# A change to a kernel

A Trainium2 kernel in raw Bass. Each change is traced through the code before it is run; then its result is given, and at the end why.

## The inputs

From the reference program:

~~~python
D_MODEL = 1024
BATCH = 1
SEQ = 256
DEPTH = 2
MEM_LEN = 256
EPS = 1e-6
SB_HEADS = 8
SB_HEAD_DIM = 64
SB_WIDTH = SB_HEADS * SB_HEAD_DIM
SB_BLOCK = 128
GLA_HEADS = 4
GLA_DK = 64
GLA_DV = 128
GLA_KW = GLA_HEADS * GLA_DK
GLA_VW = GLA_HEADS * GLA_DV
GLA_GATE_RANK = 16
GLA_GATE_TAU = 16.0
GLA_CHUNK = 64
CA_HEADS = 4
CA_HEAD_DIM = 128
CA_WIDTH = CA_HEADS * CA_HEAD_DIM
N_BRANCH = 3
IN_SPLITS = (SB_WIDTH, SB_WIDTH, SB_WIDTH, GLA_KW, GLA_KW, GLA_VW, GLA_GATE_RANK, GLA_VW, CA_WIDTH, N_BRANCH * D_MODEL)
IN_WIDTH = 3 * SB_WIDTH + 2 * GLA_KW + 2 * GLA_VW + GLA_GATE_RANK + CA_WIDTH + N_BRANCH * D_MODEL
D_FF = 2816
N_EXPERTS = 8
TOP_K = 2
D_FF_EXPERT = 3584
N_DENSE = (DEPTH + 1) // 2
N_MOE = DEPTH // 2
kernel_name = 'hybrid_sb_gla_memxattn_moe_trunk'
_drawn_inputs = setup_inputs
def setup_inputs(seed: int = 0) -> dict:
    key = jax.random.key(seed)
    ks = jax.random.split(key, 24)
    f32 = jnp.float32
    L = DEPTH
    def nrm(k, shape, fan_in):
        return jax.random.normal(k, shape, f32) * (fan_in ** -0.5)
    def gain(k, shape):
        return 1.0 + 0.1 * jax.random.normal(k, shape, f32)
    return {
        'x': jax.random.normal(ks[0], (BATCH, SEQ, D_MODEL), f32),
        'mem': jax.random.normal(ks[1], (BATCH, MEM_LEN, D_MODEL), f32),
        'mix_norm_g': gain(ks[2], (L, D_MODEL)),
        'w_in': nrm(ks[3], (L, D_MODEL, IN_WIDTH), D_MODEL),
        'sb_q_g': gain(ks[4], (L, SB_HEAD_DIM)),
        'sb_k_g': gain(ks[5], (L, SB_HEAD_DIM)),
        'gla_a_up': nrm(ks[6], (L, GLA_GATE_RANK, GLA_KW), GLA_GATE_RANK),
        'gla_a_b': 0.1 * jax.random.normal(ks[7], (L, GLA_KW), f32),
        'gla_o_g': gain(ks[8], (L, GLA_DV)),
        'ca_q_g': gain(ks[9], (L, CA_HEAD_DIM)),
        'ca_k_g': gain(ks[10], (L, CA_HEAD_DIM)),
        'mem_norm_g': gain(ks[11], (L, D_MODEL)),
        'w_mem_kv': nrm(ks[12], (L, D_MODEL, 2 * CA_WIDTH), D_MODEL),
        'w_br_sb': nrm(ks[13], (L, SB_WIDTH, D_MODEL), SB_WIDTH),
        'w_br_gla': nrm(ks[14], (L, GLA_VW, D_MODEL), GLA_VW),
        'w_br_ca': nrm(ks[15], (L, CA_WIDTH, D_MODEL), CA_WIDTH),
        'w_out': nrm(ks[16], (L, D_MODEL, D_MODEL), D_MODEL),
        'ffn_norm_g': gain(ks[17], (L, D_MODEL)),
        'ff_w_gate_up': nrm(ks[18], (N_DENSE, D_MODEL, 2 * D_FF), D_MODEL),
        'ff_w_down': nrm(ks[19], (N_DENSE, D_FF, D_MODEL), D_FF),
        'moe_w_router': nrm(ks[20], (N_MOE, D_MODEL, N_EXPERTS), D_MODEL),
        'moe_w_gate_up': nrm(ks[21], (N_MOE, N_EXPERTS, D_MODEL, 2 * D_FF_EXPERT), D_MODEL),
        'moe_w_down': nrm(ks[22], (N_MOE, N_EXPERTS, D_FF_EXPERT, D_MODEL), D_FF_EXPERT),
    }
def setup_inputs(seed=0):
    import zlib
    import numpy as np
    out = dict(_drawn_inputs(seed))
    spreads = {}
    factors = {'ca_q_g': 2.844}
    for name, (base, spread) in spreads.items():
        noise = np.random.default_rng([zlib.crc32(name.encode()), seed]).standard_normal(out[name].shape)
        drawn = base * np.exp(spread * noise) if base else spread * noise
        out[name] = __import__('jax').numpy.asarray(drawn.astype(out[name].dtype))
    for name, factor in factors.items():
        out[name] = (out[name] * factor).astype(out[name].dtype)
    return out
~~~

## The kernel

This version passes the check below. Parts that the changes do not touch are left out, as marked.

~~~python
from contextlib import ExitStack
import concourse.bass as bass
from concourse import mybir
F32 = mybir.dt.float32
F32R = mybir.dt.float32r
I32 = mybir.dt.int32
U32 = mybir.dt.uint32
ALU = mybir.AluOpType
ACT = mybir.ActivationFunctionType
AX = mybir.AxisListType
P = 128
SEQ, DM, MEM = 256, 1024, 256
# ... lines 13 to 16 left out
BW = 512
# ... lines 18 to 21 left out
D_FF, EXPERTS, D_EXP = 2816, 8, 3584
C_SBQ, C_SBK, C_SBV, C_GQK, C_GV = 0, BW, 2 * BW, 3 * BW, 4 * BW
C_GA = C_GV + GLA_HEADS * GLA_DV
C_GR = C_GA + GATE_RANK
C_CAQ = C_GR + GLA_HEADS * GLA_DV
# ... lines 27 to 33 stand in the diff
EXP_SLAB = 2048
EXP_RAW, LOAD = 21, 3
FIRST_RAW = EXP_RAW + 1
TRIPLES = (6, 0, 1, 2, 3, 4, 5)
PLACES = [LOAD * t + n for t in TRIPLES for n in range(LOAD)] + [EXP_RAW]
# ... lines 39 to 42 left out
STEP = [(c, min(DM, D_EXP - c)) for c in range(0, D_EXP, DM)]
STEPS = len(STEP)
GU = [KT * 2 * w // EXP_SLAB for _, w in STEP]
DN = [w // P * DM // EXP_SLAB for _, w in STEP]
EXP_SLABS = sum(GU) + sum(DN)
SINGLE_SLOTS = 2
SINGLE = SINGLE_SLOTS * EXP_SLABS
END = EXP_SLABS - 2 * LOAD
HT = DM // P
LANE, LANES = 32, 4
PAIR, HALVES = 2 * LANE, 2
# ... lines 54 to 59 stand in the diff
def column(n):
    return slice(n, n + 1) if type(n) is int else bass.ds(n, 1)
def is_first(i):
    return type(i) is int and i == 0
WIDE_BLOCKS, FEW_BLOCKS = 3, 2
CAP, FEW = WIDE_BLOCKS * LANE, FEW_BLOCKS * LANE
# ... lines 66 to 69 left out
SLOTS = EXPERTS + OVER
# ... lines 71 to 73 left out
class Product:
    def __init__(self, name, layer, kind, lhs, slabs, width, banks, taker):
# ... lines 76 to 84 left out
        self.set_groups(sizes, {i for i, k in enumerate(sizes) if k > 1})
# ... lines 86 to 88 left out
def product_table(w_in, w_mem_kv, w_br, w_out, ff_gu, ff_down):
# ... lines 90 to 94 left out
        p.before = [q for q in table if q.banks & banks][-3:]
# ... lines 96 to 100 left out
    def cols(name, layer, w, c, width, lhs, taker, pair=None):
# ... lines 102 to 110 left out
        add(name, layer, "cols", lhs, slabs, width, pairs[pair], taker)
# ... lines 112 to 114 left out
    for l in range(LAYERS):
        cols("mem_k", l, w_mem_kv[l], 0, BW, "xt0", "act")
        for name, c in (("sb_q", C_SBQ), ("sb_k", C_SBK), ("sb_v", C_SBV)):
            cols(name, l, w_in[l], c, BW, "xt1", "act")
        cols("mem_v", l, w_mem_kv[l], BW, BW, "xt0", "act")
        for name, c, width in (("gla_qk", C_GQK, BW), ("ca_q", C_CAQ, BW), ("gla_v", C_GV, BW),
                               ("gla_a", C_GA, GATE_RANK), ("gla_r", C_GR, BW)):
            cols(name, l, w_in[l], c, width, "xt1", "act")
        for b in range(BRANCHES):
            for h in range(2):
                cols(f"gate{h}", l, w_in[l], C_GATE + b * DM + h * BW, BW, "xt1", "act")
            rows(f"branch{b}", l, w_br[b][l], 0, 4, f"ot{b % 2}", four)
        rows("out", l, w_out[l], 0, KT, "xt0", four)
        if l == 0:
            for part in FF_PARTS:
                for c, width in part:
                    cols("ff_gate", l, ff_gu, c, width, "xt0", "act", 0)
                    cols("ff_up", l, ff_gu, D_FF + c, width, "xt0", "dve", 1)
# ... lines 133 to 135 left out
def trunk(nc, x_in, mem_in, mix_norm_g, w_in, sb_q_g, sb_k_g, gla_a_up, gla_a_b, gla_o_g, ca_q_g,
          ca_k_g, mem_norm_g, w_mem_kv, w_br_sb, w_br_gla, w_br_ca, w_out, ffn_norm_g, ff_gate_up,
          ff_down, moe_router, moe_slabs, out):
    table = product_table(w_in, w_mem_kv, (w_br_sb, w_br_gla, w_br_ca), w_out, ff_gate_up[0],
                          ff_down[0])
    flat = [s for p in table for s in p.slabs]
    PRE = len(flat)
# ... lines 143 to 145 left out
    with ExitStack() as ctx:
        def sb(name, shape, dt=F32):
            return ctx.enter_context(nc.sbuf_tensor(name, shape, dt))
        def sem(name):
            return ctx.enter_context(nc.semaphore(name))
# ... lines 151 to 155 left out
        half = sb("half", [P, 16])
# ... lines 157 to 195 left out
        exp_raw = sb("exp_raw", [P, EXP_RAW, EXP_SLAB])
        yf = sb("yf", [P, 2, WIDE_BLOCKS * OUT], F32R)
        hs = sb("hs", [P, WIDE_BLOCKS * STEP[0][1] // LANES])
# ... lines 199 to 207 left out
        exp_slots = [exp_raw[:, n, :] for n in range(EXP_RAW)] + [exp_extra[:, :]]
        route_x = exp_raw[:, 19, :].rearrange("p (t k c) -> p t k c", t=NT, k=KT)
# ... lines 210 to 255 left out
        before, excess, start_at = sm(464, E), sm(472, E), sm(480, E)
# ... lines 257 to 261 left out
        ps = ctx.enter_context(nc.psum_tensor("ps", [P, 4 * BW], F32))
        raw_ready = [sem(f"raw_ready{i}") for i in range(RAW)]
        hi_ready, lo_ready, slab_used = sem("hi_ready"), sem("lo_ready"), sem("slab_used")
        taken = {"act": sem("act_took"), "dve": sem("dve_took"), "rows": sem("tile_took")}
        tile_done, left_done = sem("tile_done"), sem("left_done")
        side_ready, side_free = sem("side_ready"), sem("side_free")
        first_tile = [sem("mem_tile0_loaded"), sem("mem_tile1_loaded")]
        mem_saved, mem_back = sem("mem_saved"), sem("mem_back")
        mem_rows_loaded = sem("mem_rows_loaded")
        mem_rows_turned, mem_gain_ready = sem("mem_rows_turned"), sem("mem_gain_ready")
        x_loaded, gain_loaded, gains_loaded = (sem(n) for n in (
            "x_loaded", "gain_loaded", "gains_loaded"))
        consts = sem("consts")
        norm_sq, norm_ms, norm_rs, norm_done = (sem(f"norm_{n}") for n in ("sq", "ms", "rs", "done"))
        turn_ready, turn_hi, turn_lo = sem("turn_ready"), sem("turn_hi"), sem("turn_lo")
        head_ms, head_rs, head_scaled, head_done = (sem(f"head_{n}") for n in (
            "ms", "rs", "scaled", "done"))
        sb_sp, sb_uu, sb_um, sb_min, sb_exp, sb_wm, sb_hi, sb_tri, sb_u_hi, sb_u_lo = (
            sem(f"sb_{n}") for n in ("softplus", "u", "u_masked", "arg", "weight", "weight_masked",
                                     "hi", "tri", "u_hi", "u_lo"))
        gla_lg, gla_la, gla_exp, gla_dec, gla_sc, gla_zero, gla_mask, gla_state, \
            gla_o, gla_scaled, gla_hi = (sem(f"gla_{n}") for n in (
                "lg", "la", "exp", "dec", "scores", "zero", "masked", "states", "o",
                "scaled", "hi"))
        ca_max, ca_exp, ca_scaled, ca_pt, ca_ptv, ca_hi = (sem(f"ca_{n}") for n in (
            "max", "exp", "scaled", "pT_act", "pT_dve", "hi"))
        branch_lo = sem("branch_lo")
        merge_step = sem("merge_step")
        ff_h, ff_hi, ff_lo = (sem(f"ff_{n}") for n in ("h", "hi", "lo"))
        act_step, dve_step, pool_step = sem("act_step"), sem("dve_step"), sem("pool_step")
        r_const, r_assign, r_gap, r_wd, r_table = (sem(f"route_{n}") for n in (
            "consts", "assigned", "gap", "weights", "table"))
        route_loaded, route_h, route_turned, route_act, route_dve, route_logit, route_pos, \
            route_count = (sem(f"route_{n}") for n in (
                "w_loaded", "h", "turned", "x_act", "x_dve", "logits", "positions", "counts"))
        sel_ready, route_sum, route_folded = sem("sel_ready"), sem("route_sum"), sem("route_folded")
        route_part, route_copied = sem("route_parts"), sem("route_copied")
        gathered, x_ready, pos_ready, selt_turned, selt_ready = (sem(n) for n in (
# ... lines 300 to 306 stand in the diff
        more_ready = [sem(f"more_ready{i}") for i in range(EXP_RAW // LOAD)]
        end_ready = [sem(f"end_ready{i}") for i in range(EXP_SLABS - END)]
        last_half_ready = sem("last_half_ready")
        def load_ready(i, j):
            rounds = EXP_SLABS // EXP_RAW
# ... lines 312 to 314 left out
            each = sum(n < END for n in range(j % EXP_RAW, EXP_SLABS, EXP_RAW))
            return i * (16 * each) + 16 * (known + j // EXP_RAW + 1 - each * len(BLOCKS_AT))
        def place(i, j):
            n = i * EXP_SLABS + j if type(i) is int else SINGLE
            return PLACES[(n + TURN) % FIRST_RAW if n < SINGLE else j % EXP_RAW]
# ... lines 320 to 325 stand in the diff
            elif j % LOAD == 0:
                pe.wait_ge(more_ready[j % EXP_RAW // LOAD], load_ready(i, j))
        def token_banks(i, blocks):
            return [range(b, min(b + (1 if is_first(i) else 2), blocks))
                    for b in range(0, blocks, 1 if is_first(i) else 2)]
        def token_column(i, b):
            if is_first(i):
                return (b + 1) * BW
            return DM + (BW if type(i) is int and i == 1 else 0) + b * OUT
        def banks_before(i):
            known = min(i, len(BLOCKS_AT)) if type(i) is int else len(BLOCKS_AT)
            return sum(len(token_banks(n, b)) for n, b in enumerate(BLOCKS_AT[:known])) + (i - known)
# ... lines 338 to 347 left out
        def hidden_rows(s, blocks, pairs):
            w = lanes_wide(s)
            if pairs:
                return hs[:, 0:blocks * w].rearrange("p (k b c) -> p b k c", b=blocks, c=LANE)
            return hs[:, 0:blocks * w].rearrange("p (b c) -> p b c", c=w)
        def paired(i):
            return not is_first(i)
        def half_rows(a, h):
            return a[h * PAIR:(h + 1) * PAIR]
        def lane(a, g):
            return a[g * LANE:(g + 1) * LANE]
        def raw_slot(j):
            return w_raw[:, j % RAW, :]
        def raw_columns(s):
            dst = raw_slot(s)[:, 0:sizes[s]]
            if len(flat[s].shape) == 3:
                return dst.rearrange("p (k n) -> p k n", k=flat[s].shape[1])
            return dst
# ... lines 366 to 413 left out
        def split_slabs(p, splits_until, side, take, edge):
            for g, group in enumerate(p.groups):
# ... lines 416 to 449 left out
        LEFT, RIGHT = slice(0, BW), slice(BW, DM)
        LEFT_K, RIGHT_K = slice(0, KT // 2), slice(KT // 2, KT)
        start_x = [a[:, :, :].rearrange("p t c -> p (t c)") for a in (tok, sq)]
        gain_columns = pa[:, 3 * BW:3 * BW + LAYERS * KT]
        def gain_halves(s):
            for p in table:
                if p.name in ("mem_k", "mem_v") and p.first <= s < p.end:
                    per = SLAB // p.width
                    k = p.layer * KT + (s - p.first) * per
                    return [(slice(n * p.width, (n + 1) * p.width), mem_gain[:, k + n:k + n + 1])
                            for n in range(per)]
            return []
        def turned_half(t, half):
            return ps[:, t * DM:(t + 1) * DM][:, half].rearrange("p (k t) -> p k t", t=P)
# ... lines 464 to 477 left out
        def hidden_tile(p):
            c = [q for q in table if q.name == "ff_up"].index(p)
            part = [x for x in FF_PARTS if FF_BLOCKS[c] in x][0]
            return (FF_BLOCKS[c][0] - part[0][0]) // P
# ... lines 482 to 487 stand in the diff
            last_gate = [p for p in table if p.name == "gate1"][-1]
            def after_last(*turn):
                return max(s + 1 for s in range(PRE - RAW, PRE) if s % RAW in turn)
            def first_slabs():
                for j in (21, 0, 1, 2, 3, 4, 20, 5, 6, 7, 17, 18, 8, 9, 10, 13, 11, 14, 12, 15, 16, 19):
# ... lines 493 to 498 left out
                    elif j == 20:
                        sp.wait_ge(slab_used, branch1.end)
                    elif j == 5:
                        sp.wait_ge(branch_lo, BRANCHES + 3)
                    elif j == 17:
                        sp.wait_ge(slab_used, last_gate.end)
# ... lines 505 to 510 left out
                    elif j == 13:
                        sp.wait_ge(slab_used, after_last(3, 4))
                    elif j == 11:
                        sp.wait_ge(lo_ready, after_last(4))
                        sp.wait_ge(slab_used, after_last(0))
                    elif j == 14:
                        sp.wait_ge(slab_used, after_last(0, 1))
                    elif j == 12:
                        sp.wait_ge(slab_used, after_last(1, 2))
                    elif j == 15:
                        sp.wait_ge(slab_used, after_last(2, 3))
                    elif j == 16:
                        sp.wait_ge(slab_used, after_last(4))
# ... lines 524 to 526 left out
                    n = (PLACES.index(j) - TURN) % FIRST_RAW
                    sp.dma_start(exp_slots[j], moe_slabs[0, n // LOAD, :, n % LOAD, :])\
                        .then_inc(first_ready[n], 16)
                    yield
            def single_slabs(e, i, js):
                for j in js:
                    sp.wait_ge(slab_used, i * EXP_SLABS + (PRE + j + 1 - FIRST_RAW))
# ... lines 534 to 539 stand in the diff
                    sp.wait_ge(slab_used, i * EXP_SLABS + (PRE + j + LOAD - EXP_RAW))
                    n, at = j % EXP_RAW, place(i, j)
                    sp.dma_start(exp_raw[:, at:at + LOAD, :].rearrange("p a n -> p (a n)"),
                                 moe_slabs[bass.ds(e, 1), j // LOAD]
                                 .rearrange("e p a n -> (e p) (a n)"))\
                        .then_inc(more_ready[n // LOAD], 16)
                for j in range(end, EXP_SLABS):
                    sp.wait_ge(slab_used, i * EXP_SLABS + (PRE + j + 1 - EXP_RAW))
                    src = moe_slabs[bass.ds(e, 1), j // LOAD, :, j % LOAD, :].rearrange("e p n -> (e p) n")
                    dst = exp_slots[place(i, j)]
                    if j < EXP_SLABS - 1:
                        sp.dma_start(dst, src).then_inc(end_ready[j - END], 16)
                        continue
                    sp.dma_start(dst[:, 0:DM], src[:, 0:DM]).then_inc(end_ready[j - END], 16)
# ... lines 554 to 560 stand in the diff
                    sp.dma_start(mem_turned[:, :], mem_parts).then_inc(mem_saved, 16)
                if s == last_down.first + RAW:
                    sp.wait_ge(slab_used, last_up.end)
                    sp.dma_start(mem_parts, mem_turned[:, :]).then_inc(mem_back, 16)
                if s == 8 * RAW:
                    sp.dma_start(route_w[:, :, :], moe_router[0].rearrange("(k p) n -> p k n", p=P))\
                        .then_inc(route_loaded, 16)
                    with nc.allow_non_contiguous_dma(reason="1024 numbers, once"):
# ... lines 569 to 575 stand in the diff
                sp.dma_start(raw_columns(s), src).then_inc(raw_ready[s % RAW], 16)
                for _ in range(EARLY.get(PRE - s, 0)):
                    next(first)
            for _ in first:
                pass
            single_slabs(0, 0, range(FIRST_RAW, EXP_SLABS))
# ... lines 582 to 588 stand in the diff
            with sp.Fori(len(BLOCKS_AT), slots) as i:
                e = sp.value_load(slot_i[0:1, bass.ds(i + 1, 1)], min_val=0, max_val=EXPERTS - 1)
                expert_slabs(e, i)
            for n in range(2 * NT):
                t, half = n // 2, (LEFT, RIGHT)[n % 2]
                sp.wait_ge(last_added, n + 1)
                sp.dma_start(result[:, t, half], xs[:, t, half]).then_inc(stored, 16)
            sp.wait_ge(stored, 2 * NT * 16)
        @block.gpsimd
        def _(pool):
# ... lines 599 to 610 left out
            def start():
                link(pool.memset(half[:, :], -0.5))
# ... lines 613 to 617 left out
                pool.wait_ge(raw_ready[1], 16)
                load_gain(0)
            def mixer_gains(l):
                for i, (g, n) in enumerate(((sb_q_g, SB_DH), (sb_k_g, SB_DH), (gla_o_g, GLA_DV),
# ... lines 622 to 648 left out
            def inverse_root(rstd=nrstd):
                nonlocal norms
                for t in range(NT):
                    norms += 1
                    pool.wait_ge(norm_ms, norms)
                    pool.tensor_tensor(rstd[:, t:t + 1], nms[:, t:t + 1], half[:, 0:1], ALU.pow)\
# ... lines 655 to 776 left out
            for n, r in enumerate(RANK_OF_SLOT):
# ... lines 778 to 784 left out
        def _(act):
# ... lines 786 to 791 left out
            def split(s):
                act.wait_ge(raw_ready[s % RAW], 16 * (s // RAW + 1))
                if s >= SPLIT:
                    act.wait_ge(slab_used, s - SPLIT + 1)
                n = sizes[s]
                dst, raw = w_hi[:, s % SPLIT, 0:n], raw_slot(s)[:, 0:n]
                for cols, scale in gain_halves(s):
                    if s == 0:
                        act.wait_ge(mem_gain_ready, 1)
                    ins = act.activation(dst[:, cols], raw[:, cols], ACT.Copy, scale=scale)
# ... lines 802 to 806 left out
                act.activation(dst, raw, ACT.Copy).then_inc(hi_ready, 1)
            done = 0
            def splits_until(n):
                nonlocal done
                while done < min(n, PRE):
# ... lines 812 to 829 left out
            def turned(dst, banks, t):
                nonlocal turns
                turns += 1
                act.wait_ge(turn_ready, turns)
                act.activation(dst[:, 0, :, t * P:(t + 1) * P],
                               banks[:, t * DM:(t + 1) * DM].rearrange("p (k t) -> p k t", k=KT),
                               ACT.Copy).then_inc(turn_hi, 1)
# ... lines 837 to 844 stand in the diff
                splits_until(2)
            def x_norm(l):
                if l == 0:
                    splits_until(3)
# ... lines 849 to 872 left out
            def route_left(t, turns):
                act.wait_ge(route_turned, turns)
                act.activation(route_x[:, t, LEFT_K, :], turned_half(t, LEFT), ACT.Copy)\
# ... lines 876 to 892 left out
            def bank(p, t):
# ... lines 894 to 897 left out
            def product(p, side, finish):
# ... lines 899 to 904 left out
                act.wait_ge(slab_used, p.end)
# ... lines 906 to 916 left out
                if p.name in NORMED:
                    for t in range(NT):
                        act.activation(tok[:, t, :], bank(p, t), ACT.Copy, scale=root(t))
                        ins = act.activation(sq[:, t, :], bank(p, t), ACT.Square, scale=root(t))
                    ins.then_inc(taken["act"], 1)
                    return
                if p.name == "gla_a":
                    at = min(p.banks) * BW
                    act.activation(gaT[0:2 * GATE_RANK, :], pa[0:2 * GATE_RANK, at:at + SEQ],
                                   ACT.Copy)\
                        .then_inc(taken["act"], 1)
                    return
                dst, func = {"mem_v": (cv, ACT.Copy), "sb_v": (sv, ACT.Copy),
                             "gla_qk": (gqk, ACT.Copy), "gla_v": (gv, ACT.Copy),
# ... lines 931 to 940 left out
                if func != ACT.Copy:
# ... lines 942 to 956 left out
            def sb_work(l):
                for c in range(SB_HEADS // 2):
                    k = 4 * l + c
                    exp_ln_table()
                    if k == 0:
                        act.wait_ge(consts, 2)
                        for n, a in enumerate((neg_tri, neg_one)):
                            act.activation(tri[:, n, :], a[:, :], ACT.Copy).then_inc(sb_tri, 1)
# ... lines 965 to 971 left out
                    act.activation(sb_parts[:, 0], sb_u, ACT.Copy).then_inc(sb_u_hi, 1)
# ... lines 973 to 981 left out
                    act.activation(ot[0][:, 0, c, :], ps[:, 0:SEQ], ACT.Copy).then_inc(sb_hi, 1)
                    yield
            def gla_work(l):
# ... lines 985 to 1003 left out
                for r in (0, GLA_CHUNK):
                    ins = act.activation(
                        scT[r:r + GLA_CHUNK, :, r:r + GLA_CHUNK],
                        ps[r:r + GLA_CHUNK, 2 * BW:4 * BW].rearrange("p (a i) -> p a i", a=8)
                        [:, :, r:r + GLA_CHUNK], ACT.Copy)
# ... lines 1009 to 1012 left out
                for par in range(2):
                    src = ps[:, par * BW:(par + 1) * BW].rearrange("p (b t d) -> p t b d", b=2, t=NT)
                    for dst, func in ((go, ACT.Copy), (sq[:, :, :], ACT.Square)):
# ... lines 1016 to 1023 left out
                for t in range(NT):
                    act.activation(ot[1][:, 0, :, t * P:(t + 1) * P],
                                   ps[:, t * BW:(t + 1) * BW].rearrange("p (h t) -> p h t", h=4),
                                   ACT.Copy, scale=head_gains[:, l, 2:3]).then_inc(gla_hi, 1)
                yield
            def ca_work(l):
# ... lines 1030 to 1045 left out
                act.activation(pT[:, 0, :, :].rearrange("p h t -> p (h t)"), ps[:, 0:2 * BW],
                               ACT.Copy).then_inc(ca_pt, 1)
# ... lines 1048 to 1050 left out
                act.activation(ot[0][:, 0, :, :].rearrange("p h t -> p (h t)"), ps[:, 0:2 * BW],
                               ACT.Copy).then_inc(ca_hi, 1)
                yield
            blocks = 0
            def ff_work(width, k0):
# ... lines 1056 to 1059 left out
                for t in range(NT):
                    act.activation(ht[:, 0, k0:k0 + n, t * P:(t + 1) * P],
                                   ps[:, t * BW:t * BW + width].rearrange("p (k t) -> p k t", k=n),
                                   ACT.Copy).then_inc(ff_hi, 1)
# ... lines 1064 to 1071 left out
            def route_copy(t):
                act.wait_ge(route_part, t + 1)
                act.activation(route_s[:, t, :], pa[:, t * DM:t * DM + P], ACT.Copy)\
# ... lines 1075 to 1082 left out
            def output(n, blocks):
                act.wait_ge(slab_used, n * EXP_SLABS + PRE)
                act.activation(yf[:, 0, 0:blocks * OUT], ps[:, 0:blocks * OUT], ACT.Copy)\
                    .then_inc(y_hi, 1)
            def expert(i, blocks, blocks_ago, blocks_next):
                used = i * EXP_SLABS + PRE
                if not is_first(i):
                    output(i, blocks_ago)
                for s in range(STEPS):
                    used += GU[s]
                    act.wait_ge(slab_used, used)
# ... lines 1094 to 1100 left out
            act.wait_ge(r_table, 1)
            slots = act.value_load(slot_i[0:1, 0:1], min_val=EXPERTS, max_val=SLOTS)
            for i in range(1, len(BLOCKS_AT)):
                expert(i, blocks_of(i), blocks_of(i - 1), blocks_of(i + 1))
# ... lines 1105 to 1113 stand in the diff
            def link(ins):
                nonlocal steps
                steps += 1
                ins.then_inc(dve_step, 1)
                dve.wait_ge(dve_step, steps)
            done = 0
            def splits_until(n):
                nonlocal done
                while done < min(n, PRE):
# ... lines 1123 to 1126 left out
                    for cols, scale in gain_halves(s):
                        ins = dve.scalar_tensor_tensor(out=dst[:, cols], in0=raw[:, cols],
                                                       scalar=scale, in1=hi[:, cols].bitcast(F32),
# ... lines 1130 to 1240 left out
            def take(p, t):
# ... lines 1242 to 1245 left out
                elif not last_out(p):
                    dve.wait_ge(slab_used, p.end)
                count = NT * (p.nth - 1) + t + 1
                if last_out(p) and t == NT - 1:
                    dve.wait_ge(left_done, 1)
                    dve.tensor_tensor(xs[:, t, LEFT], pa[:, t * DM:t * DM + BW],
                                      xs[:, t, LEFT], ALU.add).then_inc(route_sum, 1)
# ... lines 1253 to 1256 left out
                    dve.wait_ge(slab_used, p.end)
                    dve.tensor_tensor(xs[:, t, RIGHT], pa[:, t * DM + BW:(t + 1) * DM],
                                      xs[:, t, RIGHT], ALU.add).then_inc(route_sum, 1)
# ... lines 1260 to 1263 left out
                if p.name == "out" and t == NT - 1:
# ... lines 1265 to 1267 left out
                    dve.tensor_tensor(xs[:, t, RIGHT], pa[:, t * DM + BW:(t + 1) * DM],
                                      xs[:, t, RIGHT], ALU.add).then_inc(taken["rows"], 1)
# ... lines 1270 to 1289 left out
            def product(p, side, finish):
# ... lines 1291 to 1297 left out
                dve.wait_ge(slab_used, p.end)
# ... lines 1299 to 1382 left out
            def gla_work(l):
# ... lines 1384 to 1398 left out
                for t in range(NT):
                    v = ps[:, t * BW:(t + 1) * BW].rearrange("p (a b t) -> p a b t", a=2, b=2)
                    cols = slice(t * P, (t + 1) * P)
# ... lines 1402 to 1442 left out
                for t in range(NT):
                    cols = slice(t * P, (t + 1) * P)
# ... lines 1445 to 1489 left out
            def ff_work(width, k0):
# ... lines 1491 to 1494 left out
                for t in range(NT):
                    cols = slice(t * P, (t + 1) * P)
# ... lines 1497 to 1628 left out
            def choose(i, blocks):
                dve.wait_ge(selt_turned, i + 1)
                rows = [row_no[:, b:b + 1] for b in range(blocks)]
                for b, row in enumerate([pair_row] + rows[2:] if paired(i) else rows):
# ... lines 1633 to 1638 left out
            def output_lo(n, blocks):
                dve.wait_ge(y_hi, n)
                dve.tensor_tensor(yf[:, 1, 0:blocks * OUT], ps[:, 0:blocks * OUT],
                                  yf[:, 0, 0:blocks * OUT].bitcast(F32), ALU.subtract)\
                    .then_inc(y_ready, 1)
            def expert(i, blocks, blocks_ago, blocks_next):
                used = i * EXP_SLABS + PRE
                if not is_first(i):
                    output_lo(i, blocks_ago)
                for s in range(STEPS):
# ... lines 1649 to 1651 left out
                    dve.wait_ge(slab_used, used)
# ... lines 1653 to 1657 left out
                    dve.transpose(hf[:, s % 2, 0:n], hs[:, 0:n]).then_inc(e_turned, 1)
# ... lines 1659 to 1664 left out
            expert(0, blocks_of(0), 0, blocks_of(1))
            dve.wait_ge(r_table, 1)
            slots = dve.value_load(slot_i[0:1, 0:1], min_val=EXPERTS, max_val=SLOTS)
            for i in range(1, len(BLOCKS_AT)):
# ... lines 1669 to 1677 stand in the diff
                        .then_inc(last_added, 1)
        @block.tensor
        def _(pe):
            frees = 0
# ... lines 1682 to 1703 left out
            def idle_turns(n, bank):
                for _ in range(n):
                    pe.matmul(pa[:, bank * BW:bank * BW + P], ident[:, :], ident[:, :], start=True,
# ... lines 1707 to 1758 left out
            def idle_passes(n, bank):
                for _ in range(n):
                    pe.matmul(pa[:, bank * BW:(bank + 1) * BW], xt0[:, 0, 0, 0:P],
# ... lines 1762 to 1769 left out
            def product(p, side, finish):
# ... lines 1771 to 1850 left out
                def multiply_halves(group, t):
                    for c in range(2):
                        for i, n in enumerate(group):
# ... lines 1854 to 1859 left out
                            if c == 1:
                                ins.then_inc(slab_used, 1)
# ... lines 1862 to 1867 left out
                for g, group in enumerate(p.groups):
                    if g not in p.by_tile:
                        if p is table[0] and g < 2:
                            multiply_first(g).then_inc(slab_used, 1)
# ... lines 1872 to 1875 left out
                        multiply(group[0], range(NT)).then_inc(slab_used, 1)
                        side()
                        continue
                    for t in range(NT):
# ... lines 1880 to 1886 left out
                        for i, n in enumerate(group):
# ... lines 1888 to 1892 left out
                            if t == NT - 1:
                                ins.then_inc(slab_used, 1)
# ... lines 1895 to 1965 left out
            def gla_work(l):
# ... lines 1967 to 1995 left out
                for b in range(2):
                    for t in range(NT):
                        for h in range(2):
                            r = slice(h * GLA_DK, (h + 1) * GLA_DK)
                            cols = slice(t * P, (t + 1) * P)
# ... lines 2001 to 2122 left out
            def gather(n, blocks):
                ends = [part[-1] for part in token_banks(n, blocks)]
                for b in range(blocks):
                    at = token_column(n, b)
                    for t in range(NT):
                        if b == 0:
                            pe.wait_ge(sel_ready, n * NT + (t + 1))
                        for g in range(LANES):
                            ins = mm(lane(ps, g)[:, at:at + OUT],
                                     sel[:, t, b * LANE:(b + 1) * LANE],
                                     hn[:, t, g * OUT:(g + 1) * OUT],
# ... lines 2134 to 2137 left out
            def scatter_slot(n, blocks):
# ... lines 2139 to 2141 left out
                for t in range(NT):
                    for part in range(2 if pairs else 0):
                        for g in (0, 2, 1, 3):
                            c, n = g * BW + t * OUT, g % 2 * OUT
                            ins = mm(ps[:, c:c + OUT],
                                     half_rows(selT, g // 2)[:, 0, t * P:(t + 1) * P],
                                     half_rows(yf, g // 2)[:, part, n:n + OUT],
                                     part == 0 and t == 0, part == 1 and blocks == 2)
                    for part in range(2 if pairs and blocks > 2 else 0):
                        for g in range(LANES):
                            c = g * BW + t * OUT
                            ins = mm(ps[:, c:c + OUT], lane(selT, g)[:, 1, t * P:(t + 1) * P],
                                     lane(yf, g)[:, part, BW:BW + OUT], False, part == 1)
                    for b in range(0 if pairs else blocks):
                        for part in range(2):
                            for g in range(LANES):
                                c = g * BW + t * OUT
                                ins = mm(ps[:, c:c + OUT],
                                         lane(selT, g)[:, b, t * P:(t + 1) * P],
                                         lane(yf, g)[:, part, b * OUT:(b + 1) * OUT],
                                         b == 0 and part == 0 and t == 0,
# ... lines 2163 to 2177 stand in the diff
                pe.wait_ge(pos_ready, i + 1)
                for t in range(NT):
                    ins = mm(ps[:, DM + t * P:DM + (t + 1) * P],
                             pos_now[:, t:t + 1].broadcast_to([P, P]), ident[:, :], t == 0, True)
                ins.then_inc(selt_turned, 1)
            def expert(i, blocks, blocks_ago, blocks_next):
                j = 0
                def gate_and_up(s, part):
# ... lines 2186 to 2189 left out
                    for q in part:
                        wait_slab(pe, i, j)
                        for kk in range(n):
                            k = q * n + kk
                            for b in range(blocks):
                                for m, bank in enumerate(banks):
                                    if s == 0 and k == 0 and b == bank[0]:
                                        pe.wait_ge(x_ready, banks_before(i) + (m + 1))
                                for g in range(LANES):
                                    c = kk * LANES * w + g * w
                                    ins = mm(lane(pa, g)[:, b * BW:b * BW + w],
                                             xf[:, (b * KT + k) * LANE:(b * KT + k + 1) * LANE],
                                             exp_slots[place(i, j)][:, c:c + w],
                                             k == 0, k == KT - 1)
                        ins.then_inc(slab_used, 1)
                        j += 1
                def down(s, part):
# ... lines 2207 to 2212 left out
                    for qs in (part[a:a + each] for a in range(0, len(part), each)):
                        for m, q in enumerate(qs):
# ... lines 2215 to 2217 left out
                            for kk in range(n):
                                k = q * n + kk
                                if kk == 1 and j + m == EXP_SLABS - 1 and type(i) is not int:
                                    pe.wait_ge(last_half_ready, i * 16 + 16 * (1 - len(BLOCKS_AT)))
                                for h in range(HALVES):
                                    c, at = kk * DM + h * BW, k * blocks * LANE
                                    ins = mm(half_rows(ps, h)[:, 0:BW], hf[:, s % 2, at:at + PAIR],
                                             exp_slots[place(i, j + m)][:, c:c + BW],
                                             first and k == 0, last and k == HT_END - 1)
                            if blocks == FEW_BLOCKS:
                                ins.then_inc(slab_used, 1)
                        for m, q in enumerate(qs):
                            if not paired(i):
                                wait_slab(pe, i, j + m)
                            elif blocks == FEW_BLOCKS:
                                break
                            for kk in range(n):
                                k = q * n + kk
                                for b in range(2 if paired(i) else 0, blocks):
                                    at = (k * blocks + b if paired(i) else b * chunks + k) * LANE
                                    for g in range(LANES):
                                        c = kk * DM + g * OUT
                                        ins = mm(lane(ps, g)[:, b * OUT:(b + 1) * OUT],
                                                 hf[:, s % 2, at:at + LANE],
                                                 exp_slots[place(i, j + m)][:, c:c + OUT],
                                                 first and k == 0 and b * OUT % BW == 0,
                                                 last and k == HT_END - 1)
                            ins.then_inc(slab_used, 1)
# ... lines 2246 to 2270 left out
            slots = pe.value_load(slot_i[0:1, 0:1], min_val=EXPERTS, max_val=SLOTS)
            for i in range(1, len(BLOCKS_AT)):
                expert(i, blocks_of(i), blocks_of(i - 1), blocks_of(i + 1))
            with pe.Fori(len(BLOCKS_AT), slots) as i:
                expert(i, FEW_BLOCKS, FEW_BLOCKS, FEW_BLOCKS)
# ... lines 2276 to 2282 stand in the diff
def expert_slabs_in_order(gate_up, down):
    import numpy as np
    slabs = np.empty((EXPERTS, EXP_SLABS, P, EXP_SLAB), gate_up.dtype)
    j = 0
# ... lines 2287 to 2294 left out
        both = gate_up.reshape(EXPERTS, LANES, KT, LANE, 2, D_EXP)[:, :, :, :, :, c:c + w]
        both = both.transpose(0, 2, 1, 3, 4, 5)
        both = both.reshape(EXPERTS, KT, P, 2, LANES, w // LANES).transpose(0, 1, 2, 4, 3, 5)
# ... lines 2298 to 2307 left out
    slabs = slabs.reshape(EXPERTS, EXP_SLABS // LOAD, LOAD, P, EXP_SLAB)
    return np.ascontiguousarray(slabs.transpose(0, 1, 3, 2, 4))
def kernel(**inputs):
# ... lines 2311 to 2316 left out
    for name in _INS + ["moe_slabs"]:
        if name == "moe_slabs":
# ... lines 2319 to 2328 left out
~~~

## The check

Each version is built for the chip and then run in the instruction-level simulator with its race detector on. The run must end, and the outputs must be finite and agree with the reference within bounds. A version can fail by a data race, a semaphore race, a deadlock, NaN or inf, wrong values, a read of memory that it has not written, or a refusal by the build. The simulator fills memory that was never written with NaN and refuses most reads of bytes that still belong to an earlier tile.

## Change 1, to the kernel above

~~~diff
--- before.py
+++ after.py
@@ -27,7 +27,7 @@
 C_GATE = C_CAQ + CA_HEADS * CA_DH
 SLAB = 1024
 RAW, SPLIT = 5, 5
-FIRST_ACT = 1
+FIRST = 1
 AHEAD = SPLIT - 1
 CA_DELAY = 4
 GROUP = 4
@@ -54,6 +54,7 @@
 OUT = DM // LANES
 HT_END = STEP[-1][1] // P
 assert EXP_SLABS % EXP_RAW == 0 and EXP_RAW % LOAD == 0
+EARLY_SINGLE = 8 * LOAD
 TURN = (EXP_RAW - SINGLE) % FIRST_RAW
 def blocks_of(i):
     return BLOCKS_AT[i] if type(i) is int and i < len(BLOCKS_AT) else FEW_BLOCKS
@@ -300,7 +301,7 @@
             "gathered", "x_ready", "pos_ready", "selt_turned", "selt_ready"))
         e_silu, e_h, e_turned, y_ready, scattered, added = (sem(n) for n in (
             "e_silu", "e_h", "e_turned", "y_ready", "scattered", "added"))
-        y_hi, last_y = sem("y_hi"), sem("last_y")
+        y_hi, last_y, last_y_right = sem("y_hi"), sem("last_y"), sem("last_y_right")
         last_added = sem("last_added")
         stored, tail_scattered = sem("stored"), sem("tail_scattered")
         first_ready = [sem(f"first_ready{i}") for i in range(FIRST_RAW)]
@@ -320,6 +321,8 @@
         def wait_slab(pe, i, j):
             if type(i) is int and i * EXP_SLABS + j < SINGLE:
                 n = i * EXP_SLABS + j
+                if i == 1 and j >= EARLY_SINGLE:
+                    n -= j % LOAD
                 pe.wait_ge(first_ready[n % FIRST_RAW], 16 * (n // FIRST_RAW + 1))
             elif j >= END and type(i) is not int:
                 pe.wait_ge(end_ready[j - END], i * 16 + 16 * (1 - len(BLOCKS_AT)))
@@ -482,6 +485,8 @@
         @block.sync
         def _(sp):
             sp.dma_start(start_x[0], memory_in[:, 0, :]).then_inc(first_tile[0], 16)
+            for s in range(FIRST):
+                sp.dma_start(raw_columns(s), flat[s]).then_inc(raw_ready[s % RAW], 16)
             sp.dma_start(start_x[1], memory_in[:, 1, :]).then_inc(first_tile[1], 16)
             EARLY = {24: 1, 20: 1, 16: 1, 15: 1, 13: 1, 12: 1, 10: 1, 4: 1, 3: 1, 2: 1, 1: 2}
             branch1 = [p for p in table if p.name == "branch1"][-1]
@@ -534,6 +539,14 @@
                     sp.dma_start(exp_slots[place(i, j)], moe_slabs[bass.ds(e, 1), j // LOAD, :, j % LOAD, :]
                                  .rearrange("e p n -> (e p) n"))\
                         .then_inc(first_ready[(i * EXP_SLABS + j) % FIRST_RAW], 16)
+            def triple_slabs(e, i, js):
+                for j in js:
+                    at = place(i, j)
+                    sp.wait_ge(slab_used, i * EXP_SLABS + (PRE + j + LOAD - FIRST_RAW))
+                    sp.dma_start(exp_raw[:, at:at + LOAD, :].rearrange("p a n -> p (a n)"),
+                                 moe_slabs[bass.ds(e, 1), j // LOAD]
+                                 .rearrange("e p a n -> (e p) (a n)"))\
+                        .then_inc(first_ready[(i * EXP_SLABS + j) % FIRST_RAW], 16)
             def expert_slabs(e, i):
                 end = EXP_SLABS if type(i) is int else END
                 for j in range(0, end, LOAD):
@@ -554,7 +567,7 @@
                     sp.dma_start(dst[:, DM:], src[:, DM:]).then_inc(last_half_ready, 16)
             first = first_slabs()
             for s, src in enumerate(flat):
-                if s == FIRST_ACT + 2:
+                if s == FIRST + 2:
                     sp.dma_start(xs[:, :, :], tokens).then_inc(x_loaded, 16)
                 if s == 2 * RAW:
                     sp.wait_ge(turn_lo, NT)
@@ -569,7 +582,7 @@
                         sp.dma_start(route_g[:, :],
                                      ffn_norm_g[LAYERS - 1].rearrange("(k p) -> p k", p=P))\
                             .then_inc(route_loaded, 16)
-                if s < FIRST_ACT:
+                if s < FIRST:
                     continue
                 if s >= RAW:
                     sp.wait_ge(lo_ready, s - RAW + 1)
@@ -582,7 +595,8 @@
             sp.wait_ge(r_table, 1)
             slots = sp.value_load(slot_i[0:1, 0:1], min_val=EXPERTS, max_val=SLOTS)
             e = sp.value_load(slot_i[0:1, 2:3], min_val=0, max_val=EXPERTS - 1)
-            single_slabs(e, 1, range(EXP_SLABS))
+            single_slabs(e, 1, range(EARLY_SINGLE))
+            triple_slabs(e, 1, range(EARLY_SINGLE, EXP_SLABS, LOAD))
             for i in range(SINGLE_SLOTS, len(BLOCKS_AT)):
                 e = sp.value_load(slot_i[0:1, i + 1:i + 2], min_val=0, max_val=EXPERTS - 1)
                 expert_slabs(e, i)
@@ -837,8 +851,6 @@
             def start():
                 act.dma_start(mem_rows[:, :], mem_norm_g.rearrange("l (k p) -> (l k) p", p=P))\
                     .then_inc(mem_rows_loaded, 16)
-                for s in range(FIRST_ACT):
-                    act.dma_start(raw_columns(s), flat[s]).then_inc(raw_ready[s % RAW], 16)
                 turned(xt0, ps, 0)
                 splits_until(1)
                 turned(xt0, ps, 1)
@@ -1105,9 +1117,7 @@
             with act.Fori(len(BLOCKS_AT), slots) as i:
                 expert(i, FEW_BLOCKS, FEW_BLOCKS, FEW_BLOCKS)
             act.wait_ge(slab_used, slots * EXP_SLABS + PRE)
-            for b in range(FEW_BLOCKS):
-                cols = slice(b * OUT, (b + 1) * OUT)
-                act.activation(hs[:, cols], ps[:, cols], ACT.Copy).then_inc(last_y, 1)
+            act.activation(hs[:, 0:OUT], ps[:, 0:OUT], ACT.Copy).then_inc(last_y, 1)
         @block.vector
         def _(dve):
             steps = 0
@@ -1669,9 +1679,11 @@
                 expert(i, blocks_of(i), blocks_of(i - 1), blocks_of(i + 1))
             with dve.Fori(len(BLOCKS_AT), slots) as i:
                 expert(i, FEW_BLOCKS, FEW_BLOCKS, FEW_BLOCKS)
+            dve.wait_ge(slab_used, slots * EXP_SLABS + PRE)
+            dve.tensor_copy(hs[:, OUT:2 * OUT], ps[:, OUT:2 * OUT]).then_inc(last_y_right, 1)
             for t, bank in enumerate((pa, ps)):
-                dve.wait_ge(tail_scattered, t + 1)
-                for half in (LEFT, RIGHT):
+                for h, half in enumerate((LEFT, RIGHT)):
+                    dve.wait_ge(tail_scattered, HALVES * t + h + 1)
                     dve.scalar_tensor_tensor(out=xs[:, t, half], in0=bank[:, half],
                                              scalar=slot_comb[:, t, column(slots)],
                                              in1=xs[:, t, half], op0=ALU.mult, op1=ALU.add)\
@@ -2163,15 +2175,16 @@
                                          b == blocks - 1 and part == 1)
                 ins.then_inc(scattered, 1)
             def scatter_last(t, bank):
-                for n in range(FEW_BLOCKS):
-                    if t == 0:
-                        pe.wait_ge(last_y, n + 1)
-                    for h in range(HALVES):
+                if t == 0:
+                    pe.wait_ge(last_y, 1)
+                    pe.wait_ge(last_y_right, 1)
+                for h in range(HALVES):
+                    for n in range(FEW_BLOCKS):
                         c = h * BW + n * OUT
                         ins = mm(bank[:, c:c + OUT],
                                  half_rows(selT, h)[:, 0, t * P:(t + 1) * P].bitcast(F32),
                                  half_rows(hs, h)[:, n * OUT:(n + 1) * OUT], n == 0, True)
-                return ins
+                    ins.then_inc(tail_scattered, 1)
             def turn_choice(i):
                 if not is_first(i):
                     pe.wait_ge(added, i * NT + NT)
@@ -2276,7 +2289,7 @@
             pe.wait_ge(x_ready, banks_before(slots + 1))
             pe.wait_ge(selt_ready, slots)
             for t, bank in enumerate((pa, ps)):
-                scatter_last(t, bank).then_inc(tail_scattered, 1)
+                scatter_last(t, bank)
 _INS = ["x", "mem", "mix_norm_g", "w_in", "sb_q_g", "sb_k_g", "gla_a_up", "gla_a_b", "gla_o_g",
         "ca_q_g", "ca_k_g", "mem_norm_g", "w_mem_kv", "w_br_sb", "w_br_gla", "w_br_ca", "w_out",
         "ffn_norm_g", "ff_w_gate_up", "ff_w_down", "moe_w_router"]
~~~

### Trace

1. The diff, in order.
   - `FIRST_ACT` becomes `FIRST` (1). It is used in the sync loop at `s == FIRST + 2` and `s < FIRST`.
   - `EARLY_SINGLE = 8 * LOAD` is new, value 24.
   - Semaphore `last_y_right` is new.
   - `wait_slab` lowers `n` by `j % LOAD` for slot 1 from j = 24, which touches the indices of `first_ready`.
   - The sync engine now loads raw slab 0 into `w_raw` slot 0 (`raw_ready[0]`) between the two memory tiles. The same load leaves the scalar engine's `start`.
   - `triple_slabs` is new. It writes three slabs of `exp_raw` per DMA, for slot 1, j = 24 to 39 by 3.
   - At the tail, ACT copies only `ps[:, 0:OUT]` to `hs`, and DVE copies `ps[:, OUT:2 * OUT]`.
   - DVE waits on `tail_scattered` per half.
   - `scatter_last` has its loops swapped, with an increment per half. The caller drops its own increment.

2. Constants. `STEP` has widths 1024, 1024, 1024 and 512. With KT = 8, `GU` = 8, 8, 8, 4 (28) and `DN` = 4, 4, 4, 2 (14). So EXP_SLABS = 42, SINGLE = 84, END = 36, FIRST_RAW = 22 and TURN = (21 - 84) % 22 = 3. `PLACES` is 18, 19, 20, 0, 1, ..., 17, 21.

3. Does each triple land in three adjacent places? `place(1, j)` is `PLACES[(42 + j + 3) % 22]`.
   - j = 24: index 3, place 0; j = 25 and 26 give places 1 and 2.
   - j = 27, 30, 33, 36: indices 6, 9, 12, 15, places 3, 6, 9, 12.
   - j = 39: n = 81, index 18, place 15; j = 40 and 41 give 16 and 17.

   No triple crosses index 21 or 0. The source `moe_slabs[bass.ds(e, 1), j // LOAD]` is one whole group of three, and 3 x 2048 elements per partition match on both sides. It has the same form as the load in `expert_slabs`. Closed.

4. Is a triple loaded before its old contents are consumed? The wait is `i * EXP_SLABS + (PRE + j + LOAD - FIRST_RAW)`. For j = 24 this is PRE + 47. The new n = 66, 67, 68 replace n = 44, 45, 46, and the last of these is consumed at PRE + 47. For j = 39 the wait is PRE + 62, and n = 83 replaces n = 61, consumed at PRE + 62. The counts match exactly.

5. Can the PE's wait be met too early, or never? `first_ready[0]` receives n = 0, 22, 44 and then the triple at 66, which is 64 in all. For j = 24, 25 and 26, `n -= j % LOAD` gives 66, and the wait is `first_ready[0] >= 16 * 4`. In the middle, j = 32 gives n = 74 - 2 = 72 and `first_ready[6] >= 64`; the triple at j = 30 is n = 72, so it increments index 72 % 22 = 6. At the end, j = 41 gives n = 81, index 15, also 64. Index 15 had n = 15, 37 and 59 before. Step 3's list is of place indices, whereas the semaphore indices are 0, 3, 6, 9, 12, 15. Each earlier load on such a semaphore was waited for before the `slab_used` value that permits the triple, so no two loads in flight share one. Below j = 24 nothing changes.

6. Can the triples deadlock? The PE at n = 66 has released everything up to n = 65, and the triple needs only 47. A `down` group holds back at most four slabs, far fewer than the margin of 19. Slot 2 starts at n = 84 with `PLACES[0]` = 18, last held by n = 63. Its wait is PRE + 84 + 3 - 21 = PRE + 66, which covers n = 63 to 65. Closed.

7. The slab 0 move. `sp.dma_start(raw_columns(s), flat[s]).then_inc(raw_ready[s % RAW], 16)` writes slot 0 before any other user. `split(0)` waits for `raw_ready[0] >= 16`. `if s < FIRST: continue` prevents a second load, so slab 5 brings 32 as before. The sync queue waits for nothing ahead of it. ACT still starts `mem_rows`. Every printed use of `FIRST_ACT` is renamed; a use in lines left out cannot be seen.

8. `scatter_last` flags. For a given t and h, n = 0 writes columns h*512 to h*512+255 with start, clearing the bank's bits. n = 1 writes the other 256 columns without start and overwrites, because the bits are clear. In the old order the other bank's matmul stood between them, with the same result. The operands are unchanged: rows of half h feed output columns h*BW + n*OUT, which matches `down` writing `half_rows(ps, h)[:, 0:BW]`.

9. `tail_scattered`. The PE increments it at (t, h) = (0,0), (0,1), (1,0), (1,1), giving values 1 to 4. DVE waits for `HALVES * t + h + 1`, values 1 to 4. Each increment sits on the n = 1 matmul, and the Trainium skill's TensorE page says matmuls complete in program order. While DVE reads bank h, the PE writes another bank. `last_added` still receives four increments, matching `range(2 * NT)` in the sync engine.

10. Who writes `hs` before the PE reads it? ACT writes columns 0:256 and DVE writes 256:512; `hs` is 3 * 1024 / 4 = 768 wide. The PE waits for `last_y >= 1` and `last_y_right >= 1` before the first matmul. At t = 1 it overwrites `ps`, and both readers have signalled by then. Earlier `hs` readers are DVE transposes that fed the `hf` consumed by the PE before the final `slab_used`. That data is closed. A [128, 256] fp32 read from PSUM to SBUF is legal on DVE.

11. What orders the two copies against each other? ACT has `act.wait_ge(slab_used, slots * EXP_SLABS + PRE)` then `act.activation(hs[:, 0:OUT], ps[:, 0:OUT], ACT.Copy)`. DVE has `dve.wait_ge(slab_used, slots * EXP_SLABS + PRE)` then `dve.tensor_copy(hs[:, OUT:2 * OUT], ps[:, OUT:2 * OUT])`. `ps` is [P, 4 * BW] fp32, so bank 0 is columns 0 to 511, bytes 0 to 2047. ACT reads bytes 0 to 1023 and DVE bytes 1024 to 2047. Both reads are therefore in bank 0, on all four quadrants.

12. Does another wait separate them? DVE does not wait for `last_y`, and ACT does not wait for `last_y_right`. Both engines have finished the last slot's hidden work and stand at the same value, released by the last `down` matmul. Each copy streams 256 elements per partition, so the two overlap. The disjoint columns do not help. The Trainium skill's PSUM page says a ScalarE read with a VectorE read on one bank and quadrant raises `PSUM_COLLISION`, disjoint columns included, and mostly returns wrong data. The old code had ACT do both columns in queue order, with no DVE read beside them.

13. The printed neighbours keep to bank edges or an order: `route_left` takes `LEFT` of 512 columns, `output_lo` waits for `y_hi`, and `token_banks` groups whole banks. The split at OUT = 256 is the one that cuts a bank between two unordered engines.

14. Weighing. The triple loads, their readiness counts, the moved slab 0, the matmul flags and the tail counts all close. What remains is the unordered ACT and DVE read of `ps` bank 0 at the tail, met on every schedule because one increment releases both. There is no write in the pair, so a detector that asks only for a write-involving overlap would let it through; that is the main doubt. Under the rule for this memory it is a bank conflict, and the forecast is that it is reported there.

Verdict before the run: it fails with a data race (chance of passing: 40 in 100).

### Result

The version failed with a data race.

~~~text
PsumBankConflict: PSUM bank conflict (core 0): Activation READ(ps) and the earlier DVE READ(ps) both use PSUM bank 4, partitions 0-31, and nothing orders them: the earlier instruction is DVE instruction #670 and engine Activation is only synchronized with DVE instructions through #668.
Prior Instruction I-4614 : DVE TensorCopy wait:S[slab_used]>=R[DVE_tmp_4611] out=[dt.float32@hs_set+256:[[768, 128], [1, 256]]] in=[dt.float32@ps_set+256:[[2048, 128], [1, 256]]]  update:S[last_y_right]++1
Current Instruction I-2979 : ACT Activation wait:S[slab_used]>=R[Activation_tmp_2976] out=[dt.float32@hs_set:[[768, 128], [1, 256]]] in=[dt.float32@ps_set:[[2048, 128], [1, 256]], 0, 1, 0] func=ActivationFunctionType.Copy  update:S[last_y]++1
~~~

## Trying a fix

Steps 11 and 12 found this. The Activation READ feeding `last_y` and the DVE TensorCopy (#670) feeding `last_y_right` share bank 4, reported on partitions 0-31; Activation is synchronized only through #668. Splitting by `half_rows` gives each engine separate quadrants and keeps both copies unordered.

~~~diff
--- before.py
+++ after.py
@@ -1118,5 +1118,6 @@
                 expert(i, FEW_BLOCKS, FEW_BLOCKS, FEW_BLOCKS)
             act.wait_ge(slab_used, slots * EXP_SLABS + PRE)
-            act.activation(hs[:, 0:OUT], ps[:, 0:OUT], ACT.Copy).then_inc(last_y, 1)
+            act.activation(half_rows(hs, 0)[:, 0:BW], half_rows(ps, 0)[:, 0:BW], ACT.Copy)\
+                .then_inc(last_y, 1)
         @block.vector
         def _(dve):
@@ -1681,5 +1682,6 @@
                 expert(i, FEW_BLOCKS, FEW_BLOCKS, FEW_BLOCKS)
             dve.wait_ge(slab_used, slots * EXP_SLABS + PRE)
-            dve.tensor_copy(hs[:, OUT:2 * OUT], ps[:, OUT:2 * OUT]).then_inc(last_y_right, 1)
+            dve.tensor_copy(half_rows(hs, 1)[:, 0:BW], half_rows(ps, 1)[:, 0:BW])\
+                .then_inc(last_y_right, 1)
             for t, bank in enumerate((pa, ps)):
                 for h, half in enumerate((LEFT, RIGHT)):
~~~

Activation takes partitions 0-63 and DVE takes 64-127, so they share no bank and quadrant. Together they still fill columns 0 to 511 of `hs`, and the PE waits for both counts before reading `hs` or overwriting `ps`. No count or buffer size changes. The wider columns of `hs` were already free after the final `slab_used`. The remaining risk is a later tail or triple-load fault hidden by this stop. Chance of passing: 88 in 100.

The patched version passed the check.

The run confirms that the split at partition 64 clears the reported conflict and that no later fault stops the check; the patched version was not run on a chip. The patch cures the fault without an order between the copies: ACT and DVE share no bank and quadrant. It gives up no part of the change. `scatter_last` still waits for both `last_y` and `last_y_right` before its first matmul, as the change had it.

## Why change 1 failed

The deciding rule is in the Trainium skill's PSUM page: two different engines on one bank and 32-partition quadrant need an order, even for two reads of disjoint columns, while different quadrants of one bank may be used together. Before the change, both tail copies sat in ACT's own queue, and that protected them.

A chip is exposed too (not run): one increment releases both reads, and the page measured ScalarE-read with VectorE-read raising `PSUM_COLLISION`, mostly with wrong data.

The trace in hindsight. The forecast was right, and steps 11 and 12 decided it. The recount agrees: 42 slabs, TURN 3, waits PRE + 47 and PRE + 62, `first_ready` at 64, slot 2 at PRE + 66, `tail_scattered` 1 to 4. The result settles the doubt in step 14: the checker does report a pair of two reads. The patched version keeps the triple loads, the moved slab 0 and the counts per half, so those closures stand in the simulator. Step 6's "at most four slabs" rests on left-out lines that set `each`, and step 7 could not see every use of `FIRST_ACT`.

To carry over. When a PSUM read is divided between ScalarE and VectorE to run side by side, check the bank and 32-partition quadrant of each part rather than the bytes: a column split inside one bank conflicts even when both only read, while a split at partition 64 does not.
